# A change to a kernel

A Trainium2 kernel in raw Bass. Each change is traced through the code before it is run; then its result is given, and at the end why.

## The inputs

From the reference program:

~~~python
D_MODEL = 2048
BATCH = 1
SEQ = 256
DEPTH = 1
CHUNK = 64
Q_BLOCK = 128
MIX_WIDTH = D_MODEL
EPS = 1e-6
MLA_HEADS = 8
MLA_Q_LORA = 512
MLA_KV_LORA = 256
MLA_NOPE = 128
MLA_ROPE = 64
MLA_V = 128
ROPE_BASE = 10000.0
SB_HEADS = 8
SB_DIM = 64
FOX_HEADS = 8
FOX_DIM = 64
IN_SIZES = (MLA_Q_LORA, MLA_KV_LORA, MLA_ROPE, 3 * SB_HEADS * SB_DIM, 3 * FOX_HEADS * FOX_DIM, FOX_HEADS)
IN_WIDTH = MLA_Q_LORA + MLA_KV_LORA + MLA_ROPE + 3 * SB_HEADS * SB_DIM + 3 * FOX_HEADS * FOX_DIM + FOX_HEADS
OUT_SIZES = (MLA_HEADS * MLA_V, SB_HEADS * SB_DIM, FOX_HEADS * FOX_DIM)
D_FF = 4 * D_MODEL
kernel_name = 'hybrid_mla_stickbreak_fox_block'
_drawn_inputs = setup_inputs
def setup_inputs(seed: int = 0) -> dict:
    key = jax.random.key(seed)
    ks = jax.random.split(key, 20)
    n = jax.random.normal
    f32 = jnp.float32
    L, D = DEPTH, D_MODEL
    return {
        'x': n(ks[0], (BATCH, SEQ, D), f32),
        'c': n(ks[1], (BATCH, D), f32),
        'w_ada': n(ks[2], (L, D, 6 * D), f32) * (0.5 * D ** -0.5),
        'b_ada': n(ks[3], (L, 6 * D), f32) * 0.01,
        'norm_mix': 1.0 + 0.02 * n(ks[4], (L, D), f32),
        'w_in': n(ks[5], (L, D, IN_WIDTH), f32) * D ** -0.5,
        'q_norm': 1.0 + 0.02 * n(ks[6], (L, MLA_Q_LORA), f32),
        'w_uq': n(ks[7], (L, MLA_Q_LORA, MLA_HEADS * (MLA_NOPE + MLA_ROPE)), f32) * MLA_Q_LORA ** -0.5,
        'kv_norm': 1.0 + 0.02 * n(ks[8], (L, MLA_KV_LORA), f32),
        'w_ukv': n(ks[9], (L, MLA_KV_LORA, MLA_HEADS * (MLA_NOPE + MLA_V)), f32) * MLA_KV_LORA ** -0.5,
        'b_forget': 0.1 * n(ks[10], (L, FOX_HEADS), f32),
        'out_norm': 1.0 + 0.02 * n(ks[11], (L, MIX_WIDTH), f32),
        'w_out': n(ks[12], (L, MIX_WIDTH, D), f32) * MIX_WIDTH ** -0.5,
        'norm_ffn': 1.0 + 0.02 * n(ks[13], (L, D), f32),
        'w_ff1': n(ks[14], (L, D, D_FF), f32) * D ** -0.5,
        'w_ff2': n(ks[15], (L, D_FF, D), f32) * D_FF ** -0.5,
        'final_norm': 1.0 + 0.02 * n(ks[16], (D,), f32),
    }
def setup_inputs(seed=0):
    import zlib
    import numpy as np
    out = dict(_drawn_inputs(seed))
    spreads = {}
    factors = {'b_ada': 2.997,
     'norm_mix': 8.0,
     'q_norm': 8.0,
     'kv_norm': 8.0,
     'b_forget': 8.0,
     'out_norm': 21.845,
     'norm_ffn': 16.76,
     'final_norm': 24.563}
    for name, (base, spread) in spreads.items():
        noise = np.random.default_rng([zlib.crc32(name.encode()), seed]).standard_normal(out[name].shape)
        drawn = base * np.exp(spread * noise) if base else spread * noise
        out[name] = __import__('jax').numpy.asarray(drawn.astype(out[name].dtype))
    for name, factor in factors.items():
        out[name] = (out[name] * factor).astype(out[name].dtype)
    return out
~~~

## The kernel

This version passes the check below. Parts that the changes do not touch are left out, as marked.

~~~python
from contextlib import ExitStack
import numpy as np
import concourse.bass as bass
from concourse import mybir
P = 128
D, S, FF = 2048, 256, 8192
EPS = 1e-6
KT = D // P
H, QL, KVL, NOPE, ROPE, VD = 8, 512, 256, 128, 64, 128
DH = 64
CHUNK, ROPE_BASE = 64, 10000.0
MASKED = -1e30
BW = 512
UK = 2
UC = UK * BW
RING = 4
LOADS = 7
LAG = RING
U_IN = 8 * (KT // UK)
# ... lines 20 to 30 left out
ADA = 4
SH_A, SC_A, G_A, SH_M, SC_M, G_M = range(6)
PARTS = (1, 1, 2, 2, 2)
# ... lines 34 to 63 stand in the diff
USE_OUT = 42
USE_FFN = 46
# ... lines 66 to 70 left out
C_END = C_ID + P
K_ROT, K_COS, K_SIN, K_TRI, K_NEG, K_SEL, K_BF = np.cumsum([0, P, S, S, P, P, H]).tolist()
K_END = K_BF + 4 * P // 2
# ... lines 74 to 76 left out
AT_SB, AT_FX, AT_ML = 0, H, 2 * H
# ... lines 78 to 83 left out
def ada_at(t):
    if t < H:
        return range(A_X + 7 * t // 2, A_X + 7 * (t + 1) // 2)
    at = lambda i: A_X + 28 + 20 * min(15, i) // 15
    return range(at(t - H), at(t - H + 1))
def ada_out(j):
# ... lines 90 to 96 stand in the diff
            return at.enter_context(nc.sbuf_tensor(name, shape, dt))
        def sem(name):
            return ctx.enter_context(nc.semaphore(name))
        raw = sb("raw", [P, LOADS, UK, BW])
# ... lines 101 to 103 left out
        ada = sb("ada", [P, ADA, D // 2])
        c_rep = sb("c_rep", [P, D])
        tmp = sb("tmp", [P, 4, S])
        tmp2 = sb("tmp2", [P, 4, S])
        cols = sb("cols", [P, C_END])
        mod = sb("mod", [P, 6, KT])
# ... lines 110 to 112 left out
        half_sum = sb("half_sum", [P, 2])
        part_sum = sb("part_sum", [P, 6 * KT])
        rstd = sb("rstd", [P, 2, S])
        small = sb("small", [P, KT])
        row = sb("row", [P, 2, HEADS])
# ... lines 118 to 130 left out
        with ExitStack() as r:
            pT = sb("pT", [P, 8, S], F32, r)
# ... lines 133 to 135 left out
            v_sb = sb("v_sb", [P, 2, BW], F32, r)
            v_fx = sb("v_fx", [P, 2, BW], F32, r)
            consts = sb("consts", [P, K_END + 56], F32, r)
            with ExitStack() as v:
                xn = sb("xn", [P, KT, S], F32, v)
# ... lines 141 to 154 stand in the diff
        ident = cols[:, C_ID:C_ID + P]
        y0 = el[:, :, 0:S]
        fx, fl = tmp2[0:H, 3, :], tmp2[0:H, 2, :]
        packed = consts[:, K_BF:K_END].bitcast(BF16)
# ... lines 159 to 161 left out
        probs = [scratch(tmp)[:, i * 384:i * 384 + 384] for i in range(2)]
        ps = [ctx.enter_context(nc.psum_tensor(f"ps{i}", [P, 4, 512], F32)) for i in range(2)]
# ... lines 164 to 170 stand in the diff
        psum_ready = sem("psum_ready")
        psum_free = sem("psum_free")
        ada_done = sem("ada_done")
        silu_step = sem("silu_step")
        c_spread, c_kept = sem("c_spread"), sem("c_kept")
# ... lines 176 to 209 left out
        c_back = sem("c_back")
        result_ready = sem("result_ready")
# ... lines 212 to 218 stand in the diff
        def set_of(use):
            return quarters(split(use))
        latents = ps[0][:, 0:2, :]
        def in_use(p, b):
# ... lines 223 to 229 stand in the diff
            if b < 2:
                return pT[:, 4 * b:4 * b + 4, :]
            at = 4 * (b - 2) - (4 if b > V_BLOCKS[0] else 0)
            return qk[:, at:at + 4, :]
        def part_psum(b, use):
            return split(use) if b in V_BLOCKS else set_of(use)
        def ada_in_part(p, b):
# ... lines 237 to 253 stand in the diff
            return ps[0][:, 1, :] if pair < 4 else ps[0][:, pair % 2, :]
        @block.sync
        def _(sp):
            def load_unit(u):
                slot = u % LOADS
                if u >= LOADS:
                    sp.wait_ge(*lo_ready(u - LOADS))
# ... lines 261 to 298 stand in the diff
                    ahead += 1
                for _ in LAT_OF[t] if t < len(LAT_OF) else ():
                    load_unit(u)
                    u += 1
            load_unit(u)
# ... lines 304 to 314 left out
            for j in range(4):
                sp.wait_ge(result_ready, 4 * j + 4)
                src = (tmp, tmp2, sq, ssq)[j]
                sp.dma_start(out[:, 4 * j * S:(4 * j + 4) * S], scratch(src)).then_inc(ld_out, 16)
            sp.wait_ge(ld_out, 64)
        @block.scalar
        def _(sc):
            def hi(u):
                sc.wait_ge(raw_full[u % LOADS], 16 * (u // LOADS + 1))
# ... lines 324 to 336 left out
            def rough(n, halves=1):
                sc.wait_ge(mean_done, n)
                sc.activation(y0[:, 0:halves, :], rstd[:, 0:halves, :], ACT.Ln).then_inc(ln_step, 1)
                sc.wait_ge(ln_step, n)
                sc.activation(y0[:, 0:halves, :], y0[:, 0:halves, :], ACT.Exp, scale=-0.5).then_inc(root_done, 1)
            def mix_operand(j):
                sc.wait_ge(gain_ready, j + 1)
                sc.wait_ge(*((xn_first, j + 1) if j < 2 else (xn_rest, j // 2)))
                if j >= 2:
                    sc.wait_ge(op_lo, j - 1)
                else:
                    sc.wait_ge(psum_ready, READY_XS)
                for k in range(2):
                    ins = sc.activation(tmp[:, 2 * (j % 2) + k, :], xn[:, 2 * j + k, :], ACT.Identity,
                                        bias=mod[:, SH_A, 2 * j + k:2 * j + k + 1],
                                        scale=gain[:, 2 * j + k:2 * j + k + 1])
                ins.then_inc(t_done, 1)
                sc.wait_ge(t_done, j + 1)
                sc.activation(hT[:, 2 * j:2 * j + 2, 0, :], tmp[:, 2 * (j % 2):2 * (j % 2) + 2, :],
                              ACT.Copy).then_inc(op_hi, 1)
            def operand_hi(n, dst, bias):
                sc.wait_ge(t_ready, scaled(n) + 1)
                t = tmp[:, 2 * (n % 2):2 * (n % 2) + 2, :]
                if bias is None:
                    sc.activation(dst[:, :, 0, :], t, ACT.Copy).then_inc(op_hi, 1)
                else:
                    sc.activation(dst[:, 0, 0, :], t[:, 0, :], ACT.Identity, bias=bias[:, 0:1])
                    sc.activation(dst[:, 1, 0, :], t[:, 1, :], ACT.Identity, bias=bias[:, 1:2]).then_inc(op_hi, 1)
            sc.preload_act_table_set("natural_log_exp_and_others")
            sc.wait_ge(ld_cols, 16)
            sc.activation(c_act[:, :], cols[:, C_C:C_C + KT], ACT.Exp, scale=-1.0).then_inc(silu_step, 1)
# ... lines 368 to 375 stand in the diff
            u = RING
            for p, n in enumerate(PARTS):
                for b in range(BLOCKS):
                    for _ in range(n):
                        hi(u)
                        u += 1
                    if p == 0:
                        sc.wait_ge(unit_used, b + 1)
# ... lines 384 to 397 stand in the diff
                    elif b == 4:
                        sc.wait_ge(forget_step, 1)
                        sc.activation(fl, fx, ACT.Abs).then_inc(forget_step, 1)
                        sc.wait_ge(forget_step, 2)
                        sc.activation(fl, fl, ACT.Exp, scale=-1.0).then_inc(forget_step, 1)
                        sc.wait_ge(forget_step, 3)
# ... lines 404 to 411 stand in the diff
                        operand_hi(R_CQ + 2, lat[:, 4:6, :, :], None)
                    elif b == 7:
                        sc.wait_ge(part_done, 8 * p + 6)
                        sc.activation(qk[:, 8:12, :], qk[:, 8:12, :], ACT.Copy, scale=DH ** -0.5).then_inc(q_scaled, 1)
            dests = [q_nope[:, 0:4, :], q_nope[:, 4:8, :], rope_raw[:, :, :], k_nope[:, 0:4, :],
                     k_nope[:, 4:8, :], v_mla[:, :, 0:BW], v_mla[:, :, BW:2 * BW]]
            def read_latent(n):
                sc.wait_ge(unit_used, B_LAT + LAT_OF[n][-1] + 1)
                src = latents if n >= 5 else quarters(latents)
                sc.activation(dests[n], src, ACT.Copy, scale=(NOPE + ROPE) ** -0.5 if n < 3 else 1.0)\
                    .then_inc(latent_read, 1)
            def soft_parts(i):
# ... lines 424 to 431 left out
                sc.activation(e, e, ACT.Ln, bias=cols[:, C_ONE:C_ONE + 1]).then_inc(ln_done, 1)
            def stick_probs(i):
# ... lines 434 to 436 left out
                sc.activation(pt[:, i % 2, :], z_bank(i)[:, 0:3 * P], ACT.Exp).then_inc(stick_ready, 1)
            def soft_probs(j):
                p, at, s = probs[j % 2], soft_place(j), score_bank(j)
# ... lines 440 to 446 left out
                sc.activation(p[:, P:3 * P], s[:, P:3 * P], ACT.Exp, bias=mx[:, j, 1:2],
                              accum_out=row[:, 1, at:at + 1]).then_inc(probs_ready, 1)
# ... lines 449 to 466 left out
            def out_hi(pair):
                sc.wait_ge(out_turned, pair + 1)
                for k in range(2):
                    kt = (2 * pair + k + 8) % KT
# ... lines 471 to 474 left out
            for t in range(STEPS):
# ... lines 476 to 484 left out
                if t == 3:
                    sc.wait_ge(forget_step, 6)
                    sc.activation(foxG[32:32 + H, :], foxA[0:H, :], ACT.Copy, scale=-1.0).then_inc(neg_f_ready, 1)
# ... lines 488 to 507 left out
            out_hi(3)
            hi(B_OUT + LAG + 2)
            square_outputs(3)
# ... lines 511 to 517 stand in the diff
            out_hi(5)
            out_hi(6)
# ... lines 520 to 527 left out
            for j in range(8):
                if j == 0:
                    sc.wait_ge(ada_done, A_GM)
                operand_hi(R_FFN + j, hT[:, 2 * j:2 * j + 2, :, :], mod[:, SH_M, 2 * j:2 * j + 2])
            for half in range(2):
                base = B_FF + half * (U_FF1 + U_FF2)
                use1 = (USE_FF1A, USE_FF1B)[half]
                for it in range(4):
                    for b in range(2):
# ... lines 537 to 542 left out
                        sc.activation(act[:, 4 * b + 8 * it:4 * b + 8 * it + 4, 0, :], tmp2[:, :, :],
                                      ACT.Copy).then_inc(act_hi, 1)
# ... lines 545 to 561 left out
        def _(gp):
# ... lines 563 to 565 left out
            def lo(u):
                slot = u % RING
# ... lines 568 to 614 left out
            for n, at in enumerate((AT_SB, AT_FX)):
                gp.wait_ge(head_scaled, n + 1)
                for q in range(2):
                    o = o_tok[:, q, H * VD + n * BW:H * VD + (n + 1) * BW].rearrange("p (h d) -> p h d", d=DH)
                    gp.tensor_tensor(o, o, hss[:, q, at:at + H].unsqueeze(2).to_broadcast([P, H, DH]),
                                     ALU.mult).then_inc(normed, 1)
            for j in range(U_OUT - LAG):
                lo(B_OUT + LAG + j)
                if j == 8:
                    gp.memset(ssq[:, :, :], 0.0).then_inc(zeroed, 1)
# ... lines 625 to 628 left out
            gp.memset(ssq[:, :, :], 0.0).then_inc(zeroed, 1)
# ... lines 630 to 633 left out
        def _(ve):
            def lo(u):
                slot = u % RING
                ve.wait_ge(hi_done, u + 1)
                ve.tensor_tensor(w_lo[:, slot, :, :], raw[:, u % LOADS, :, :], w_hi[:, slot, :, :].bitcast(F32),
                                 ALU.subtract).then_inc(lo_vec, 1)
# ... lines 640 to 660 stand in the diff
                                        ALU.mult, ALU.add)
            def invert(n, halves=1):
                y, t, r = y0[:, 0:halves, :], tmp2[:, 0:halves, :], rstd[:, 0:halves, :]
                ve.wait_ge(root_done, n)
                ve.scalar_tensor_tensor(out=t, in0=y, scalar=-0.5, in1=y, op0=ALU.mult,
                                        op1=ALU.mult).then_inc(newton, 1)
                ve.wait_ge(newton, 2 * n - 3)
                ve.tensor_tensor(t, t, r, ALU.mult).then_inc(newton, 1)
                ve.wait_ge(newton, 2 * n - 2)
                ve.scalar_tensor_tensor(out=r, in0=t, scalar=1.5, in1=y, op0=ALU.add,
                                        op1=ALU.mult).then_inc(rstd_ready, 1)
                ve.wait_ge(rstd_ready, n)
            def make_gain(g, c, k0, n, last):
                ve.wait_ge(ada_done, last + 1)
                ve.tensor_tensor(gain[:, k0:k0 + n], mod[:, g, k0:k0 + n], cols[:, c + k0:c + k0 + n],
                                 ALU.mult).then_inc(gain_ready, 1)
# ... lines 677 to 700 left out
            def add_block(p, b):
                use, dst = in_use(p, b), part_dest(b)
# ... lines 703 to 705 left out
                ve.wait_ge(unit_used, 8 * PART_AT[p] + PARTS[p] * (b + 1))
                ve.tensor_tensor(dst, dst, part_psum(b, use), ALU.add).then_inc(part_done, 1)
                ve.wait_ge(part_done, 8 * p + b + 1)
                ve.sem_inc(psum_free, 1)
            def gate_block(use, used, step, blocks, blk, g, it):
                ve.wait_ge(unit_used, used + step * it)
                for n in range(4):
                    x = xT[:, blk + n, :]
                    ins = ve.scalar_tensor_tensor(out=x, in0=set_of(use)[:, n, :], scalar=mod[:, g, blk + n:blk + n + 1],
                                                  in1=x, op0=ALU.mult, op1=ALU.add).then_inc(x_new, 1)
# ... lines 716 to 719 left out
            for n, g in enumerate((SC_A, SC_M)):
                ve.tensor_scalar(plus_one[:, n * KT:(n + 1) * KT], cols[:, C_B + KT * g:C_B + KT * g + KT], 1.0, None,
                                 ALU.add).then_inc(one_added, 1)
            ve.wait_ge(silu_step, 1)
            den = small[:, 0:KT]
            ve.tensor_scalar(den, c_act[:, :], 1.0, None, ALU.add).then_inc(silu_step, 1)
            ve.wait_ge(silu_step, 2)
            ve.reciprocal(den, den).then_inc(silu_step, 1)
            ve.wait_ge(silu_step, 3)
# ... lines 729 to 735 stand in the diff
                ins.then_inc(gain_ready, 1)
            def mix_lo(j):
# ... lines 738 to 740 left out
            def latent_means():
# ... lines 742 to 748 left out
                ve.wait_ge(ld_const, 16)
                ve.tensor_tensor(sp[:, 0, 0:S], pT[:, T_KR, :], consts[:, K_COS:K_COS + S], ALU.mult).then_inc(kr_term, 1)
                ve.wait_ge(kr_turned, 1)
                ve.tensor_tensor(sp[:, 1, 0:S], banks[:, 1, 0:S], consts[:, K_SIN:K_SIN + S],
                                 ALU.mult).then_inc(kr_term, 1)
                ve.wait_ge(kr_term, 2)
                ve.sem_inc(psum_free, 1)
                ve.tensor_tensor(pT[:, T_KR, :], sp[:, 0, 0:S], sp[:, 1, 0:S], ALU.add).then_inc(rope_done, 1)
# ... lines 757 to 771 stand in the diff
            ve.wait_ge(rstd_ready, 1)
            for p, n in enumerate(PARTS):
                last = p + 1 == len(PARTS)
                for b in range(BLOCKS):
                    todo = list(ada_in_part(p, b))
# ... lines 777 to 787 left out
                    for a in todo[:1]:
                        ada_tile(a)
                    if not last:
                        if p == 0 and b == 6:
                            mix_lo(1)
                        if p and b == 4:
# ... lines 794 to 807 stand in the diff
                    if last and b == 3:
                        ve.tensor_scalar(fx, pT[0:H, T_F, :], cols[0:H, C_BF:C_BF + 1], None,
# ... lines 810 to 815 stand in the diff
                                        cols[:, C_QN + 2 * m:C_QN + 2 * m + 2], 0)
                    if p:
# ... lines 818 to 822 left out
            def softplus(i):
# ... lines 824 to 826 left out
                ve.scalar_tensor_tensor(out=sp[:, i % 2, :], in0=z_bank(i)[:, 0:3 * P], scalar=0.0,
                                        in1=el[:, i % 2, :], op0=ALU.max, op1=ALU.add).then_inc(softplus_done, 1)
            def soft_max(j):
                s = score_bank(j)
                ve.wait_ge(scores_done, H + j + 1)
# ... lines 832 to 838 stand in the diff
                                        (22, group_bank(4), 4 * VD, 2), (24, group_bank(5), 6 * VD, 2))[n]
                ve.wait_ge(out_ready, ready)
                ve.tensor_copy(o_tok[:, :, c:c + 2 * P].rearrange("p q (h d) -> p h q d", h=heads),
                               src.rearrange("p (h q d) -> p h q d", h=heads, q=2))\
                    .then_inc(out_read, 1)
            def sum_outputs(n):
                at, heads = ((AT_SB, 8), (AT_FX, 8), (AT_ML, 4), (AT_ML + 4, 4))[n]
                ve.wait_ge(out_squared, n + 1)
                ve.tensor_reduce(hss[:, :, at:at + heads],
                                 scratch(tmp2).rearrange("p (q h d) -> p q h d", q=2, h=heads), AX.X,
                                 ALU.add).then_inc(out_summed, 1)
            def head_mean(n, at, count, feats):
                h, r, t = hss[:, :, at:at + count], row[:, :, at:at + count], ht[:, :, at:at + count]
                ve.scalar_tensor_tensor(out=t, in0=r, scalar=EPS, in1=r, op0=ALU.mult,
                                        op1=ALU.mult).then_inc(head_step, 1)
                ve.wait_ge(head_step, n)
                return ve.scalar_tensor_tensor(out=h, in0=h, scalar=1.0 / feats, in1=t, op0=ALU.mult, op1=ALU.add)
            def head_newton(n, at, count):
                h, y, t = hss[:, :, at:at + count], hy[:, :, at:at + count], ht[:, :, at:at + count]
                ve.wait_ge(head_ln, (n // 4) * 2 + 2)
                ve.scalar_tensor_tensor(out=t, in0=y, scalar=-0.5, in1=y, op0=ALU.mult,
                                        op1=ALU.mult).then_inc(head_step, 1)
                ve.wait_ge(head_step, n + 1)
                ve.tensor_tensor(t, t, h, ALU.mult).then_inc(head_step, 1)
                ve.wait_ge(head_step, n + 2)
                ve.scalar_tensor_tensor(out=h, in0=t, scalar=1.5, in1=y, op0=ALU.add,
                                        op1=ALU.mult).then_inc(head_scaled, 1)
            def out_lo(pair):
                ve.wait_ge(op_hi, R_O + pair + 1)
                for k in range(2):
                    kt = (2 * pair + k + 8) % KT
# ... lines 870 to 932 left out
            ve.wait_ge(c_back, 1)
# ... lines 934 to 946 left out
            mean(USE_FFN, 1, 0, D).then_inc(mean_done, 1)
# ... lines 948 to 955 left out
            for half in range(2):
                base = B_FF + half * (U_FF1 + U_FF2)
                use1 = (USE_FF1A, USE_FF1B)[half]
                for it in range(8):
                    for j in range(8):
                        lo(base + LAG + 8 * it + j)
                        if half == 0 and j == 1 and it == 0:
                            ve.wait_ge(c_kept, 2)
                        if half == 0 and j % 2 == 1:
                            ada_tile(A_GM + 4 * it + j // 2)
                    n = 8 * half + it + 1
                    ve.wait_ge(relu_done, n)
                    if n > 1:
                        ve.wait_ge(act_lo, n - 1)
                    ve.scalar_tensor_tensor(out=tmp2[:, :, :], in0=set_of(use1 + it), scalar=0.0, in1=tmp[:, :, :],
                                            op0=ALU.max, op1=ALU.mult).then_inc(relu2, 1)
# ... lines 972 to 978 left out
                if half == 0:
                    ve.wait_ge(ada_done, A_END)
# ... lines 981 to 1001 left out
        def _(pe):
# ... lines 1003 to 1005 left out
            def unit(u, banks, rhs, kt0, ready, first, last):
                slot, low = u % RING, w_lo[:, u % RING, :, :]
# ... lines 1008 to 1023 left out
            def turned_unit(u, acc, lhs, kt0, ready, first, last):
                slot, low = u % RING, w_lo[:, u % RING, :, :]
                pe.wait_ge(*ready)
# ... lines 1027 to 1043 left out
            def residual_sums(use, bank, added, squares):
                s = ps[use % 2][:, bank, 0:S]
                pe.wait_ge(ssq_done, added)
                for k in range(4):
                    pe.matmul(s, ones, ssq[:, k, :], start=(k == 0), stop=False)
                for k in range(4):
                    pe.wait_ge(sq_done, squares + k + 1)
                    ins = pe.matmul(s, ones, sq[:, k, :], start=False, stop=(k == 3))
# ... lines 1052 to 1058 stand in the diff
            pe.wait_ge(silu_step, 4)
            for h in range(2):
                for k in range(8):
                    ins = pe.matmul(crep_ps[h][:, k * P:(k + 1) * P],
                                    c_act[:, 8 * h + k:8 * h + k + 1].to_broadcast([P, P]), ident,
                                    start=True, stop=True)
                ins.then_inc(c_spread, 1)
            for k in range(KT):
                if k % 4 == 0:
# ... lines 1068 to 1074 stand in the diff
                    product(8 * PART_AT[p] + n * b, n, in_use(p, b), hT, 2 * PART_AT[p],
                            lambda j: (op_lo, PART_AT[p] + j + 1), turned=b in V_BLOCKS)
                    if p + 1 == len(PARTS) and b == 3:
# ... lines 1078 to 1089 left out
                        pe.wait_ge(ld_const, 16)
                        pe.matmul(banks[:, 1, 0:S], consts[:, K_ROT:K_ROT + P], pT[:, T_KR, :], start=True,
                                  stop=True).then_inc(kr_turned, 1)
            def latent(n):
                if n:
                    pe.wait_ge(latent_read, n)
                else:
                    pe.wait_ge(psum_free, USE_OUT)
# ... lines 1098 to 1108 left out
            def stick_scores(i):
# ... lines 1110 to 1113 left out
                if i == 0:
                    pe.wait_ge(q_scaled, 1)
                    pe.wait_ge(psum_free, USE_OUT + 1)
                if i == 2:
                    pe.wait_ge(ada_done, A_X)
# ... lines 1119 to 1131 left out
            def weigh(o, p, v, d):
                pe.matmul(o[:, 0:d], p[:, 0:P], v[:, 0, :], start=True, stop=True)
                pe.matmul(o[:, d:2 * d], p[:, P:2 * P], v[:, 0, :], start=True, stop=False)
                return pe.matmul(o[:, d:2 * d], p[:, 2 * P:3 * P], v[:, 1, :], start=False, stop=True)
            def stick_weigh(i):
                pe.wait_ge(stick_ready, i + 1)
# ... lines 1138 to 1144 stand in the diff
                n, tile, r = j % H, j % H // 2, DH * (j % 2)
                if j < 2:
                    pe.wait_ge(stick_ready, H - 1 + j)
                    pe.wait_ge(q_scaled, 2)
                elif j == 2:
# ... lines 1150 to 1172 left out
            def soft_weigh(j):
                g, n, d = out_group(j), j % H, DH if j < H else VD
                v = v_fx if j < H else v_mla
                first = j % (4 if j < H else 2) == 0
                at = 0 if first else j % (4 if j < H else 2) * 2 * d
# ... lines 1178 to 1182 left out
            def out_turn(pair):
# ... lines 1184 to 1190 left out
                for k in range(2):
                    kt = (2 * pair + k + 8) % KT
# ... lines 1193 to 1249 left out
def shape_constants():
    c = np.zeros((P, K_END), np.float32)
    m = np.arange(P)
    low = m % ROPE < ROPE // 2
    c[m[low] + ROPE // 2, K_ROT + m[low]] = -1.0
    c[m[~low] - ROPE // 2, K_ROT + m[~low]] = 1.0
    inv = np.float32(ROPE_BASE) ** (-np.arange(0, ROPE, 2, dtype=np.float32) / np.float32(ROPE))
    ang = np.arange(S, dtype=np.float32)[None, :] * inv[m % (ROPE // 2)][:, None]
    c[:, K_COS:K_COS + S] = np.cos(ang)
    c[:, K_SIN:K_SIN + S] = np.sin(ang)
    q, k = m[:, None], m[None, :]
    c[:, K_TRI:K_TRI + P] = np.where(q >= k, -1.0, 0.0)
    c[:, K_NEG:K_NEG + P] = -1.0
    small = [np.eye(P)] + [np.where(allowed, 0.0, MASKED)
                           for allowed in (q < k, k <= q, k < (q // CHUNK + 1) * CHUNK)]
    halves = (np.concatenate(small, axis=1).astype(np.float32).view(np.uint32) >> 16).astype(np.uint16)
    c[:, K_BF:K_END] = np.ascontiguousarray(halves).view(np.float32)
    for n in range(H):
        c[[n, 32 + n], K_SEL + n] = 1.0
    return c
# ... lines 1270 to 1272 left out
def kernel(x, c, w_ada, b_ada, norm_mix, w_in, q_norm, w_uq, kv_norm, w_ukv, b_forget,
# ... lines 1274 to 1286 left out
    parts += [
        uq[:, :, :NOPE].reshape(QL, -1), uq[:, :, NOPE:].reshape(QL, -1),
        ukv[:, :, :NOPE].reshape(KVL, -1), ukv[:, :, NOPE:].reshape(KVL, -1), np.roll(a(w_out)[0], -H * VD, axis=0)]
    before_out = len(parts) - 1
    for h in range(2):
        parts += [w_ff1[:, h * FF // 2:(h + 1) * FF // 2], w_ff2[h * FF // 2:(h + 1) * FF // 2]]
    parts = [units_of(w) for w in parts]
# ... lines 1294 to 1300 stand in the diff
        v = feature_columns(v)
        cols[:, at:at + v.shape[1]] = v
    cols[:, C_C:C_C + D // P] = feature_columns(a(c)[0])
    cols[:H, C_BF] = a(b_forget)[0]
# ... lines 1305 to 1311 stand in the diff
    y = nc.dram_tensor("y", (P, KT * S), F32, kind="ExternalOutput").ap()
    hybrid_block(nc, *aps, y)
    r = run_bass_kernel_spmd(nc, [{f"in_{n}": v for n, v in arrays.items()}], core_ids=[0])
    got = r.results[0]["y"]
    return np.ascontiguousarray(got.reshape(P, KT, S).transpose(2, 1, 0).reshape(1, S, D))
~~~

## The check

Each version is built for the chip and then run in the instruction-level simulator with its race detector on. The run must end, and the outputs must be finite and agree with the reference within bounds. A version can fail by a data race, a semaphore race, a deadlock, NaN or inf, wrong values, a read of memory that it has not written, or a refusal by the build. The simulator fills memory that was never written with NaN and refuses most reads of bytes that still belong to an earlier tile. The race detector takes semaphore waits and drains, with what follows from them, as order. Queue order serves between TensorE's matmuls and transposes, except in the row-tile case below; on another engine it does not order a compute instruction's write after an earlier compute instruction's read, whatever the distance. It also counts as data races, when nothing orders them, two engines on one PSUM bank and 32-partition quadrant, reads included; two matmuls from different row tiles of one tiling mode into one bank and quadrant; and two Pool instructions in which different Q7 cores both read or both write the same 16 partitions, the cores being counted from each operand's start partition. A wait on an engine's compute instruction covers its earlier compute instructions. Most reads of SBUF or PSUM bytes last written under another tensor's name are refused, padding included.

## Change 1, to the kernel above

~~~diff
--- before.py
+++ after.py
@@ -34,30 +34,33 @@
 PART_AT = (0, 1, 2, 4, 6, 8)
 BLOCKS = 8
 V_BLOCKS = (4, 7)
-A_GA, A_SHM, A_SCM, A_GM, A_END = 64, 96, 128, 160, 192
+A_GA, A_SHM, A_SCM, A_GM, A_END = 32, 64, 96, 128, 160
+WHOLE = 4
 A_EARLY = 18
 A_X, A_OUT = A_GA + A_EARLY, A_GA + A_EARLY + 48
-WIDE = 7
-A_WIDE = A_GA - A_GA % WIDE
 def ada_of(a):
-    if A_GA <= a < A_GM:
-        m, half = (a - A_GA, 1) if a < A_X else (a - A_X, 0) if a < A_OUT else (a - A_OUT + A_EARLY, 1)
+    if a < A_GA:
+        return (SC_A, SH_A)[a % 2], a // 2, None
+    if a < A_GM:
+        m, half = (a - A_GA, 0) if a < A_X else (a - A_X, 1) if a < A_OUT else (a - A_OUT + A_EARLY, 0)
         return (G_A, SH_M, SC_M)[m // KT], m % KT, half
     pair, side, half = a // 4, a % 2, a % 4 // 2
-    if a < A_GA:
-        return (SC_A, SH_A)[side], pair, half
     return G_M, pair % 8 * 2 + side, half
 def ada_part(a):
     return a - A_GA if a < A_X else a - A_X if a < A_OUT else a - A_OUT + A_EARLY
 def ada_slot(a):
-    return a % WIDE if a < A_WIDE else (a - A_WIDE) % ADA
+    return a % WHOLE if a < A_GA else (a - A_GA) % ADA
 def ada_round(a):
-    return a // WIDE + 1 if a < A_WIDE else A_WIDE // WIDE + (a - A_WIDE) // ADA + 1
+    return a // WHOLE + 1 if a < A_GA else (a - A_GA) // ADA + 1
 def ada_before(a):
-    return a - WIDE if a < A_WIDE + ADA else a - ADA
-ADA_STOPS = ((8, 9, 10, 12, 14, 16, 17, 18, 19), (19, 21, 23, 25, 27, 29, 31, 32, 32),
-             (32, 35, 38, 41, 44, 46, 48, 48, 48), (48, 51, 54, 57, 60, 62, 64, 64, 64),
-             (64, 67, 70, 73, 75, 77, 78, 80, 82))
+    return a - WHOLE if a < A_GA else A_GA - WHOLE + (a - A_GA) // 2 if a < A_GA + ADA else a - ADA
+ADA_STOPS = ((4, 4, 5, 6, 7, 8, 8, 9, 10), (10, 11, 12, 12, 13, 14, 15, 16, 16),
+             (16, 17, 18, 20, 21, 22, 24, 24, 24), (24, 25, 26, 28, 29, 30, 32, 32, 32),
+             (32, 35, 38, 41, 43, 44, 46, 48, 50))
+def ada_ahead(u):
+    if u < 6:
+        return 3 + u
+    return min(8 + (8 * (u - 6) + 12) // 13, 16 + max(0, u - 18) // 2) if u < 51 else 32 + 3 * (u - 51) // 2
 USE_XS = 0
 USE_IN = 1
 USE_LST = 37
@@ -90,7 +93,7 @@
     at = lambda i: A_OUT + (A_GM - A_OUT) * min(25, max(0, i - 4)) // 25
     return range(at(j), at(j + 1))
 T_CQ, T_CKV, T_KR, T_F = 0, 4, 6, 7
-def hybrid_block(nc, xt_in, cols_in, consts_in, w_ada, weights, out):
+def hybrid_block(nc, xt_in, cols_in, consts_in, w_whole, w_ada, weights, out):
     ctx = ExitStack()
     with ctx:
         def sb(name, shape, dt=F32, at=ctx):
@@ -141,14 +144,16 @@
             o_tok = sb("o_tok", [P, 2, D], F32, r)
             with ExitStack() as v:
                 lat = sb("lat", [P, 6, 2, S], F32R, v)
+                pt = sb("pt", [P, 2, 3 * P], F32, v)
             with ExitStack() as v:
-                ada_more = sb("ada_more", [P, WIDE - ADA, D // 2], F32, v)
-                pt = sb("pt", [P, 2, 3 * P], F32, v)
+                ada_more = sb("ada_more", [P, 4, D // 2], F32, v)
                 el = sb("el", [P, 2, 3 * P], F32, v)
                 sp = sb("sp", [P, 2, 3 * P], F32, v)
         act = sb("act", [P, HALF, 2, S], F32R)
-        ssq = sb("ssq", [P, 4, S])
-        sq = sb("sq", [P, 4, S])
+        with ExitStack() as v:
+            sb("gap", [P, S], F32, v)
+            ssq = sb("ssq", [P, 4, S], F32, v)
+            sq = sb("sq", [P, 4, S], F32, v)
         squares = (tmp, tmp2, sq, qk[:, 0:4, :])
         rope_raw = tmp
         ones = cols[:, C_ONE:C_ONE + P]
@@ -164,7 +169,8 @@
         ld_cols, ld_const, ld_out = sem("ld_cols"), sem("ld_const"), sem("ld_out")
         ld_x = [sem(f"ld_x{i}") for i in range(4)]
         raw_full = [sem(f"raw_full{i}") for i in range(LOADS)]
-        ada_full = [sem(f"ada_full{i}") for i in range(WIDE)]
+        whole_full = [sem(f"whole_full{i}") for i in range(WHOLE)]
+        ada_full = [sem(f"ada_full{i}") for i in range(ADA)]
         hi_done = sem("hi_done")
         lo_pool, lo_vec = sem("lo_pool"), sem("lo_vec")
         unit_used = sem("unit_used")
@@ -212,7 +218,9 @@
         block = ctx.enter_context(nc.Block())
         def split(use):
             if USE_OUT <= use < USE_FFN:
-                return (ps[0][:, 2:4, :], ps[1][:, 0:2, :])[(use - USE_OUT) % 2]
+                return (ps[1][:, 2:4, :], ps[0][:, 2:4, :])[(use - USE_OUT) % 2]
+            if use < USE_OUT:
+                return ps[0][:, 2 * (use % 2):2 * (use % 2) + 2, :]
             return ps[use % 2][:, 0:2, :]
         def quarters(banks):
             return banks.rearrange("p b (h t) -> p (b h) t", h=2)
@@ -223,7 +231,8 @@
             return USE_IN + 8 * p + b + (1 if USE_IN + 8 * p + b >= USE_LST else 0)
         def lo_ready(u):
             return (lo_pool, u + 1) if u < B_FF else (lo_vec, u - B_FF + 1)
-        crep_ps = [ps[h][:, 2:4, :].rearrange("p b n -> p (b n)") for h in range(2)]
+        crep_all = ps[1][:, :, :].rearrange("p b n -> p (b n)")
+        crep_ps = [crep_all[:, h * D // 2:(h + 1) * D // 2] for h in range(2)]
         def part_dest(b):
             if b in V_BLOCKS:
                 return v_sb[:, :, :] if b == V_BLOCKS[0] else v_fx[:, :, :]
@@ -237,17 +246,21 @@
             return range(ADA_STOPS[p][b], ADA_STOPS[p][b + 1])
         def ada_room(a):
             slot = ada_slot(a)
-            return ada[:, slot, :] if slot < ADA else ada_more[:, slot - ADA, :]
+            if a >= A_GA:
+                return ada[:, slot, :]
+            return (ada if slot < 2 else ada_more)[:, slot % 2 * 2:slot % 2 * 2 + 2, :].rearrange("p s n -> p (s n)")
+        def ada_landed(a):
+            return (whole_full if a < A_GA else ada_full)[ada_slot(a)]
         def scaled(n):
             return n - 16 if n >= R_FFN else n - 8
         def z_bank(i):
-            return ps[1][:, i % 3, :]
+            return (ps[0][:, 2, :], ps[0][:, 3, :], ps[1][:, 0, :])[i % 3]
         def score_bank(j):
-            return (ps[1][:, 0, :], ps[1][:, 1, :], ps[0][:, 0, :])[j % 3]
+            return (ps[0][:, 2, :], ps[0][:, 3, :], ps[0][:, 0, :])[j % 3]
         def out_group(j):
             return j // 4 if j < H else 2 + (j - H) // 2
         def group_bank(g):
-            return ps[1][:, 2 + g % 2, :]
+            return ps[1][:, g % 2, :]
         def soft_place(j):
             return AT_FX + j
         def late_bank(pair):
@@ -261,38 +274,24 @@
                 sp.dma_start(raw[:, slot, :, :].rearrange("p k n -> p (k n)"),
                              weights[u, :, :]).then_inc(raw_full[slot], 16)
             def load_ada(a):
-                if a >= WIDE:
+                if a >= WHOLE:
                     sp.wait_ge(ada_done, ada_before(a) + 1)
-                sp.dma_start(ada_room(a), w_ada[a, :, :]).then_inc(ada_full[ada_slot(a)], 16)
+                sp.dma_start(ada_room(a), w_whole[a, :, :] if a < A_GA else w_ada[a - A_GA, :, :])\
+                    .then_inc(ada_landed(a), 16)
             sp.dma_start(cols[:, :], cols_in).then_inc(ld_cols, 16)
             load_ada(0)
             for b in range(4):
                 sp.dma_start(xT[:, 4 * b:4 * b + 4, :].rearrange("p k t -> p (k t)"),
                              xt_in[:, 4 * b * S:(4 * b + 4) * S]).then_inc(ld_x[b], 16)
-            for a in range(1, 7):
-                load_ada(a)
-            u, ahead = 0, 7
-            for _ in range(LOADS + 1):
-                load_unit(u)
-                u += 1
-                if ahead < WIDE + 5:
+            ahead = 1
+            for u in range(U_IN + LOADS + 1):
+                if u == 48:
+                    sp.dma_start(consts[:, 0:K_END], consts_in).then_inc(ld_const, 16)
+                while ahead < min(ada_ahead(u), A_X + ADA - 1):
                     load_ada(ahead)
                     ahead += 1
-            for p, n in enumerate(PARTS):
-                if p + 2 == len(PARTS):
-                    sp.dma_start(consts[:, 0:K_END], consts_in).then_inc(ld_const, 16)
-                for b in range(BLOCKS):
-                    stop = ada_in_part(p, b).stop
-                    room = stop + (WIDE if stop + WIDE <= A_WIDE else ADA) - 1
-                    for _ in range(n):
-                        if ahead < room:
-                            load_ada(ahead)
-                            ahead += 1
-                        load_unit(u)
-                        u += 1
-                    while ahead < room:
-                        load_ada(ahead)
-                        ahead += 1
+                load_unit(u)
+            u = U_IN + LOADS + 1
             for t in range(STEPS):
                 while ahead < ada_at(t).stop + ADA:
                     load_ada(ahead)
@@ -368,8 +367,8 @@
             for b in range(4):
                 sc.wait_ge(ld_x[b], 16)
                 sc.activation(squares[b][:, :, :], xT[:, 4 * b:4 * b + 4, :], ACT.Square).then_inc(sq_done, 1)
+            rough(1)
             hi(0)
-            rough(1)
             mix_operand(0)
             for u in range(1, RING):
                 hi(u)
@@ -384,14 +383,18 @@
                         sc.activation(part_dest(b), part_psum(b, in_use(0, b)), ACT.Copy).then_inc(part_done, 1)
                         sc.wait_ge(part_done, b + 1)
                         sc.sem_inc(psum_free, 1)
-                        if b == 5:
-                            mix_operand(1)
-                    elif p + 1 < len(PARTS):
-                        if b == 4:
-                            mix_operand(PART_AT[p + 1])
-                        if b == (6 if n == 1 else 7):
-                            mix_operand(PART_AT[p + 2] - 1)
-                    elif b == 3:
+                    if p == 0 and b == 5:
+                        mix_operand(1)
+                    if 1 <= p < len(PARTS) - 1 and b == 4:
+                        mix_operand(PART_AT[p + 1])
+                    if 1 <= p < len(PARTS) - 1 and b == (6 if n == 1 else 7):
+                        mix_operand(PART_AT[p + 2] - 1)
+                    if p == 2 and b < 2:
+                        h = b
+                        sc.activation(c_rep[:, h * D // 2:(h + 1) * D // 2], crep_ps[h], ACT.Copy).then_inc(c_kept, 1)
+                    if p + 1 < len(PARTS):
+                        pass
+                    elif b == 2:
                         sc.wait_ge(part_done, 8 * p + 2)
                         sc.activation(sq[:, :, :], pT[:, T_CQ:T_CQ + 4, :], ACT.Square).then_inc(sq_done, 1)
                         sc.activation(tmp2[:, 0:2, :], pT[:, T_CKV:T_CKV + 2, :], ACT.Square).then_inc(sq_done, 1)
@@ -404,8 +407,8 @@
                         sc.activation(fl, fl, ACT.Ln, bias=cols[0:H, C_ONE:C_ONE + 1]).then_inc(forget_step, 1)
                         sc.wait_ge(part_done, 8 * p + 3)
                         sc.activation(qk[:, 0:4, :], qk[:, 0:4, :], ACT.Copy, scale=DH ** -0.5).then_inc(q_scaled, 1)
+                        rough(2, halves=2)
                     elif b == 5:
-                        rough(2, halves=2)
                         operand_hi(R_CQ, lat[:, 0:2, :, :], None)
                         operand_hi(R_CQ + 1, lat[:, 2:4, :, :], None)
                     elif b == 6:
@@ -511,7 +514,7 @@
             hi(B_OUT + LAG + 3)
             head_rough(2, AT_ML, H)
             sc.wait_ge(c_kept, 2)
-            sc.activation(crep_ps[1], c_rep[:, D // 2:D], ACT.Copy).then_inc(c_back, 1)
+            sc.activation(crep_ps[0], c_rep[:, 0:D // 2], ACT.Copy).then_inc(c_back, 1)
             for j in range(4, 7):
                 hi(B_OUT + LAG + j)
             out_hi(4)
@@ -640,21 +643,23 @@
             def ada_tile(a):
                 room = ada_room(a)
                 g, kt, half = ada_of(a)
-                if A_GA <= a < A_GM:
+                if a < A_GA:
+                    first, last, part, c = True, True, None, crep_all
+                elif a < A_GM:
                     m = ada_part(a)
-                    second = a >= A_OUT or A_X <= a < A_X + A_EARLY
-                    part, c = part_sum[:, m:m + 1], crep_ps[half]
+                    last = a >= A_OUT or A_X <= a < A_X + A_EARLY
+                    first, part, c = not last, part_sum[:, m:m + 1], crep_ps[half]
                 else:
-                    second = half == 1
-                    part, c = half_sum[:, a % 2:a % 2 + 1], crep_ps[half] if a < A_GA else c_rep[:, half * D // 2:(half + 1) * D // 2]
+                    first, last = half == 0, half == 1
+                    part, c = half_sum[:, a % 2:a % 2 + 1], c_rep[:, half * D // 2:(half + 1) * D // 2]
                 bias = cols[:, C_B + KT * g + kt:C_B + KT * g + kt + 1] if g not in (SC_A, SC_M) else \
                     plus_one[:, kt:kt + 1] if g == SC_A else plus_one[:, KT + kt:KT + kt + 1]
-                ve.wait_ge(ada_full[ada_slot(a)], 16 * ada_round(a))
+                ve.wait_ge(ada_landed(a), 16 * ada_round(a))
                 if a >= 2:
                     ve.wait_ge(ada_done, a - 1)
                 ve.tensor_tensor_reduce(out=room, in0=room, scale=1.0,
-                                        scalar=part if second else bias, in1=c, op0=ALU.mult, op1=ALU.add,
-                                        accum_out=mod[:, g, kt:kt + 1] if second else part
+                                        scalar=bias if first else part, in1=c, op0=ALU.mult, op1=ALU.add,
+                                        accum_out=mod[:, g, kt:kt + 1] if last else part
                                         ).then_inc(ada_done, 1)
             def mean(use, bank, half, width):
                 return ve.tensor_scalar(rstd[:, half, :], ps[use % 2][:, bank, 0:S], 1.0 / width, EPS,
@@ -729,7 +734,7 @@
             ve.tensor_tensor(c_act[:, :], cols[:, C_C:C_C + KT], den, ALU.mult).then_inc(silu_step, 1)
             ve.wait_ge(one_added, 2)
             def mix_gain(j):
-                ve.wait_ge(ada_done, 8 * j + 8)
+                ve.wait_ge(ada_done, 4 * j + 4)
                 for k in range(2 * j, 2 * j + 2):
                     ins = ve.tensor_scalar(gain[:, k:k + 1], mod[:, SC_A, k:k + 1],
                                            cols[:, C_MIX + k:C_MIX + k + 1], None, ALU.mult)
@@ -757,15 +762,13 @@
             def normed_tiles(b):
                 ve.tensor_tensor(xn[:, 4 * b:4 * b + 4, :], xT[:, 4 * b:4 * b + 4, :],
                                  rstd[:, 0, :].unsqueeze(1).to_broadcast([P, 4, S]), ALU.mult).then_inc(xn_rest, 1)
-            ve.wait_ge(c_spread, 1)
+            ve.wait_ge(c_spread, 2)
             ada_tile(0)
-            ada_tile(1)
             ve.wait_ge(psum_ready, READY_XS)
             mean(USE_XS, 0, 0, D).then_inc(mean_done, 1)
             ve.wait_ge(mean_done, 1)
             ve.sem_inc(psum_free, 1)
-            ve.wait_ge(c_spread, 2)
-            for a in range(2, 8):
+            for a in range(1, 4):
                 ada_tile(a)
             mix_gain(0)
             mix_lo(0)
@@ -794,14 +797,11 @@
                             mix_lo(PART_AT[p + 1])
                         if p and b == 7:
                             mix_lo(PART_AT[p + 2] - 1)
-                    if p == 2 and b >= 6:
-                        h = b - 6
-                        ve.tensor_copy(c_rep[:, h * D // 2:(h + 1) * D // 2], crep_ps[h]).then_inc(c_kept, 1)
-                    if last and b == 5:
+                    if last and b == 6:
                         operand_lo(R_CQ, lat[:, 0:2, :, :], None)
                         operand_lo(R_CQ + 1, lat[:, 2:4, :, :], None)
                         scaled_pair(R_CQ + 2, pT[:, T_CKV:T_CKV + 2, :], cols[:, C_KVN:C_KVN + 2], 1)
-                    if last and b == 6:
+                    if last and b == 7:
                         operand_lo(R_CQ + 2, lat[:, 4:6, :, :], None)
                     for a in todo[1:]:
                         ada_tile(a)
@@ -810,6 +810,7 @@
                                          ALU.add).then_inc(forget_step, 1)
                     if last and b == 4:
                         latent_means()
+                    if last and b == 5:
                         invert(2, halves=2)
                         for m in range(2):
                             scaled_pair(R_CQ + m, pT[:, T_CQ + 2 * m:T_CQ + 2 * m + 2, :],
@@ -832,7 +833,7 @@
                 ve.tensor_reduce(mx[:, j, 0:1], s[:, 0:P], AX.X, ALU.max, negate=True).then_inc(max_done, 1)
                 ve.tensor_reduce(mx[:, j, 1:2], s[:, P:3 * P], AX.X, ALU.max, negate=True).then_inc(max_done, 1)
             def read_group(n):
-                ready, src, c, heads = ((4, ps[1][:, 3, :], H * VD, 4), (8, ps[1][:, 3, :], H * VD + 4 * DH, 4),
+                ready, src, c, heads = ((4, ps[1][:, 1, :], H * VD, 4), (8, ps[1][:, 1, :], H * VD + 4 * DH, 4),
                                         (12, group_bank(0), H * VD + H * DH, 4),
                                         (16, group_bank(1), H * VD + H * DH + 4 * DH, 4),
                                         (18, group_bank(2), 0, 2), (20, group_bank(3), 2 * VD, 2),
@@ -1052,7 +1053,7 @@
                 ins.then_inc(psum_ready, 1)
             def keep_warm(n):
                 for _ in range(n):
-                    pe.matmul(ps[1][:, 0, 0:S], pT[:, 0, 0:P], pT[:, 0, :], start=True, stop=True)
+                    pe.matmul(ps[0][:, 3, 0:S], pT[:, 0, 0:P], pT[:, 0, :], start=True, stop=True)
             pe.wait_ge(warm_ready, 1)
             keep_warm(4)
             pe.wait_ge(ld_cols, 16)
@@ -1068,7 +1069,7 @@
                     pe.wait_ge(sq_done, k // 4 + 1)
                 ins = pe.matmul(ps[0][:, 0, 0:S], ones, squares[k // 4][:, k % 4, :], start=(k == 0), stop=(k == KT - 1))
             ins.then_inc(psum_ready, 1)
-            pe.wait_ge(ada_done, 6)
+            pe.wait_ge(ada_done, 3)
             keep_warm(5)
             for p, n in enumerate(PARTS):
                 for b in range(BLOCKS):
@@ -1138,7 +1139,7 @@
                 if i == 4:
                     pe.wait_ge(out_read, 1)
                 at = i % 4 * 2 * DH
-                weigh(ps[1][:, 3, at:at + 2 * DH], pt[:, i % 2, :], v_sb[:, :, i * DH:(i + 1) * DH],
+                weigh(ps[1][:, 1, at:at + 2 * DH], pt[:, i % 2, :], v_sb[:, :, i * DH:(i + 1) * DH],
                       DH).then_inc(out_ready, 1)
             def soft_scores(j):
                 s = score_bank(j)
@@ -1294,7 +1295,9 @@
     parts[before_out] = parts[before_out][[8 * b + k for b, k in zip(OUT_BLOCK, OUT_K)]]
     weights = np.concatenate(parts)
     ada = a(w_ada)[0].T.reshape(6, KT, P, D)
-    ada = np.stack([ada[g, kt, :, half * (D // 2):(half + 1) * (D // 2)] for g, kt, half in map(ada_of, range(A_END))])
+    whole = np.stack([ada[g, kt] for g, kt, _ in map(ada_of, range(A_GA))])
+    ada = np.stack([ada[g, kt, :, half * (D // 2):(half + 1) * (D // 2)]
+                    for g, kt, half in map(ada_of, range(A_GA, A_END))])
     cols = np.zeros((P, C_END), f32)
     for at, v in ((C_B, a(b_ada)[0]), (C_MIX, a(norm_mix)[0]), (C_FFN, a(norm_ffn)[0]),
                   (C_OUT, a(out_norm)[0]), (C_FIN, final_norm), (C_QN, a(q_norm)[0]), (C_KVN, a(kv_norm)[0])):
@@ -1305,7 +1308,7 @@
     cols[:, C_ONE:C_ONE + P] = 1.0
     cols[:, C_ID:] = np.eye(P, dtype=f32)
     xt = a(x)[0].reshape(S, KT, P).transpose(2, 1, 0).reshape(P, -1)
-    arrays = {"xt": xt, "cols": cols, "consts": shape_constants(), "ada": ada, "weights": weights}
+    arrays = {"xt": xt, "cols": cols, "consts": shape_constants(), "whole": whole, "ada": ada, "weights": weights}
     arrays = {n: np.ascontiguousarray(v) for n, v in arrays.items()}
     nc = bacc.Bacc("TRN2", target_bir_lowering=False, num_devices=1, dynamic_dma_scratch_size=1024)
     aps = [nc.dram_tensor(f"in_{n}", v.shape, F32, kind="ExternalInput").ap() for n, v in arrays.items()]
~~~

### Trace

1. Hunks in order.
- Constants: A_GA goes 64→32, with WHOLE=4 full-width tiles for a<32. `ada_of`, `ada_slot`, `ada_round`, `ada_before`, `ADA_STOPS` change and `ada_ahead` is new.
- A `w_whole` input is added.
- SBUF: `ada_more` goes from 3 to 4 rows, `pt` moves beside `lat`, and a 1 KiB `gap` stands before `ssq`/`sq`.
- Semaphores: `whole_full`[4] and `ada_full`[4].
- PSUM: `split` for use<42 lies in ps[0]; `crep_all` fills all of ps[1]; `z_bank`, `score_bank` and `group_bank` move.
- `ada_room` and `ada_landed`; the SP load loop is rewritten.
- ACT: `rough(1)` moves, the `c_rep` copies arrive at p==2, b<2, and the latent steps are rescheduled; `c_back` now restores half 0.
- DVE: `ada_tile`, `mix_gain`, the `c_spread` wait, and the two `c_rep` copies removed.
- PE: `keep_warm` bank, its `ada_done` wait and the `stick_weigh` bank. Host: the arrays.

2. Do slots and rounds agree? Tiles 0..3 go to whole slots 0..3, round 1; tile 31 goes to slot 3, round 8. Slots 0 and 1 lie on `ada` rows 0-1 and 2-3. Tile 32 writes `ada` row 0, last read by tile 28; `ada_before(32)` = 28+0 = 28. Tiles 33, 34, 35 give 28, 29, 29, which match rows 1, 2, 3. From tile 36, a-4 applies. Whole loads count on `whole_full` and half loads on `ada_full`, each from round 1. `load_ada` waits on `ada_done` for the reader before reuse.

3. Can SP stall for ever? u=0 gives `ada_ahead`=3, so tiles 1 and 2 load. u=5 gives 8, so tile 7 waits for tile 3, which precedes every unit on DVE. u=18 gives min(20,16)=16, so tile 15 waits for tile 11 at (p=1,b=1), about unit 9, already loaded. u=57 gives 41, so tile 40 waits for tile 36 at (4,1), about unit 51. u=65 gives 53, so tile 52 waits for tile 48 at (4,7), and units through 63 are already loaded. No cycle appears in these trips.

4. SBUF. `lat` is 6·2·256·4 = 12288 bytes and `pt` adds 3072, ending at 15360. `ada_more` is 16384, so `el` and `sp` start beyond `pt`. The second group ends at 16384+6144=22528, against 21504 before: 1 KiB of growth, the size of `gap`. The full total cannot be formed. `lat` is written in p=4, whereas the last `ada_more` tile, 31, belongs to p=3; `operand_hi` waits on `t_ready`, raised by later DVE work.

5. Operands of the whole tile: `room` is [P,2048] in SBUF and `crep_all` is [P,2048] over four PSUM banks. Only one tensor input is in PSUM, which the Trainium skill allows for VectorE. `c_spread` ≥2 precedes tile 0, so all four banks hold c. Bias is the seed since `first` is true, and `accum_out` is `mod`. For half tiles, 32..49 use half 0, 50..67 finish half 1, 68..97 start half 1, and 98..127 finish half 0, consistent with `ada_of`.

6. `keep_warm` writes ps[0] bank 3; `mean(USE_XS, ...)` reads ps[0] bank 0. Use 1 then takes banks 2:4 on the same PE queue. Different banks separate the two engines here.

7. The moved copy. Before, DVE did `ve.tensor_copy(c_rep..., crep_ps[h])` on the same engine that reads crep in `ada_tile`, in banks no other engine was touching. Now ACT runs `sc.activation(c_rep[...], crep_ps[h], ACT.Copy).then_inc(c_kept, 1)` at p=2, b=0 and b=1. It reads ps[1] banks 0-1, then 2-3. At that time DVE runs tiles 16 (b=0), 17 (b=1), 18 and 19 (b=2), each with `c = crep_all`, all four banks, all partitions. The Trainium skill says that ScalarE and VectorE reading one bank and quadrant together raise a collision, reads against reads included. Is there an order?

8. Order from DVE to ACT. On ACT, `mix_operand(3)` at (1,6) waits `gain_ready` ≥4, and `mix_gain(3)` waits `ada_done` ≥16, so tiles 0..15 precede the copy. Next, `hi` runs for units 20 and 21 at (2,0), since u starts at RING=4 and 16 units came before. Those waits concern raw data and, at most, ring slots freed by units 16 and 17. Those units need operands 2 and 3 and free banks from part 1, not `mod` from tile 16. No printed ACT wait names `ada_done` 17.

9. Order from ACT to DVE. `ada_tile(16)` waits only on `ada_landed(16)` and `ada_done` ≥15. Its load waits for tile 12, so neither wait includes the copy. `c_kept` is awaited on DVE much later, at the FFN. The earliest indirect chain is `hi(22)`, after copy 0, then unit 22's use, then `add_block(2,3)`, which needs `unit_used` 16+2·4=24. Tiles 16 to 19 are issued before that. Lines 777 to 787 are hidden but untouched, and the printed waits leave tiles 16, 17 and 18 unordered with both copies.

10. Could the copy of half 1 fare better? It reads banks 2-3 after `hi(23)`, which again has no wait on tile 17 or 18, while `crep_all` spans those banks. The same overlap stands.

11. The remaining ps[1] reuse. `stick_scores` waits `ada_done` A_X at i==2 before `z_bank(2)` = ps[1] bank 0. By then half 0 is finished and the readers from tile 50 use half 1 in banks 2-3, apart from `group_bank` in 0-1. `c_back` restores half 0 into banks 0-1, and A_OUT onward reads it after `ve.wait_ge(c_back, 1)`. The even USE_OUT set is banks 2:4 of ps[1], freed at A_OUT. The waits of hidden lines there cannot be traced.

12. `mean` still selects `ps[use % 2]`, while `split(37)` is now ps[0][:,2:4]. If the hidden `latent_means` calls `mean(USE_LST, ...)`, the bank would disagree; the deciding lines are left out, so this is not counted.

13. Weighing: slots, rounds, loads and operands close. The ACT copies of `crep_ps` against DVE's `crep_all` reads in part 2 have no semaphore order on the printed lines and share PSUM banks and quadrants. That comes before any latent or attention doubt. The forecast is a data race by PSUM bank conflict.

Verdict before the run: it fails with a data race (chance of passing: 10 in 100).

### Result

The version failed with a data race.

~~~text
PsumBankConflict: PSUM bank conflict (core 0): Activation READ(ps1) and the earlier DVE READ(ps1) both use PSUM bank 4, partitions 0-31, and nothing orders them: the earlier instruction is DVE instruction #61 and engine Activation is only synchronized with DVE instructions through #58.
Prior Instruction I-3121 : DVE TENSOR_TENSOR_REDUCE wait:S[ada_done]>=15 out=[dt.float32@ada_set:[[4096, 128], [1, 2048]], dt.float32@mod_set+24:[[96, 128], [1, 1]]] in=[dt.float32@ada_set:[[4096, 128], [1, 2048]], dt.float32@ps1_set:[[2048, 128], [1, 2048]], dt.float32@plus_one_set+8:[[32, 128], [1, 1]], 1] isa_opcode=174 verify=True op_name=TENSOR_TENSOR_REDUCE rd1_en=True subdim=0 shape=CustomDveShape.TTSS imm2=0.0 row=1 perf_max=0 stateful=False 
Current Instruction I-1239 : ACT Activation out=[dt.float32@c_rep_set:[[2048, 128], [1, 1024]]] in=[dt.float32@ps1_set:[[2048, 128], [1, 1024]], 0, 1, 0] func=ActivationFunctionType.Copy  update:S[c_kept]++1
~~~

## Trying a fix

Steps 7 to 9 found it: I-3121, waiting `ada_done` 15, is tile 16; I-1239 copies half 0; bank 4 is ps[1] bank 0. Both copies need a place between tiles 15 and 16. For step 12's doubt, `mean` is changed too.

~~~diff
--- before.py
+++ after.py
@@ -390,7 +390,7 @@
                     if 1 <= p < len(PARTS) - 1 and b == (6 if n == 1 else 7):
                         mix_operand(PART_AT[p + 2] - 1)
-                    if p == 2 and b < 2:
-                        h = b
-                        sc.activation(c_rep[:, h * D // 2:(h + 1) * D // 2], crep_ps[h], ACT.Copy).then_inc(c_kept, 1)
+                    if p == 2 and b == 0:
+                        for h in range(2):
+                            sc.activation(c_rep[:, h * D // 2:(h + 1) * D // 2], crep_ps[h], ACT.Copy).then_inc(c_kept, 1)
                     if p + 1 < len(PARTS):
                         pass
@@ -656,4 +656,6 @@
                     plus_one[:, kt:kt + 1] if g == SC_A else plus_one[:, KT + kt:KT + kt + 1]
                 ve.wait_ge(ada_landed(a), 16 * ada_round(a))
+                if a == 16:
+                    ve.wait_ge(c_kept, 2)
                 if a >= 2:
                     ve.wait_ge(ada_done, a - 1)
@@ -663,5 +665,6 @@
                                         ).then_inc(ada_done, 1)
             def mean(use, bank, half, width):
-                return ve.tensor_scalar(rstd[:, half, :], ps[use % 2][:, bank, 0:S], 1.0 / width, EPS,
+                src = split(use) if use == USE_LST else ps[use % 2]
+                return ve.tensor_scalar(rstd[:, half, :], src[:, bank, 0:S], 1.0 / width, EPS,
                                         ALU.mult, ALU.add)
             def invert(n, halves=1):
~~~

`gain_ready` 4 puts tiles 0 to 15 before both copies, and `c_kept` 2 puts tile 16 after them. Before the copies ACT needs units 20 and 21 and at most unit 17's use, for which blocks through (1,7) suffice, so no wait cycle shows. The `mean` edit rests on left-out lines writing `split(USE_LST)`. The rescheduled latent steps and the moved attention banks may hide another fault. Chance of passing: 66 in 100.

The patched version passed the check.

The run bears out the order: tiles 0 to 15, both copies, tile 16. It cures the fault and keeps the copies on ACT; DVE now waits for them before tile 16, and the overlap so removed was the fault itself; not run on a chip. "Both copies need a place between tiles 15 and 16" is too narrow: a `ve.tensor_copy` after `ada_tile(0)` would also serve. The `mean` hunk guesses at left-out lines, was not run alone and is unproven.

## Why change 1 failed

The deciding rule is in the message and in the Trainium skill's PSUM page: two engines on one bank and quadrant collide, ScalarE and VectorE reads included. Before the change `ve.tensor_copy` made the copies on DVE, the engine that reads `crep_ps` in `ada_tile`, so no second engine was there. On a chip, overlapping reads would raise the error and mostly return wrong data; not run.

The trace in hindsight. Steps 7 to 9 decided it, and the message agrees with them.

Step 3 is false in "u=18 gives min(20,16)=16": the first term is 8 + (8·12+12)//13 = 8 + 8 = 16, so it is min(16,16). The load count does not change.

Step 12's doubt over `mean` and `split(37)` rested on left-out lines. The patched version changes `mean` for `USE_LST`. The `ps[1]` reuse of step 11 stands in the patched version. The copy of half 1, step 10, is not named in the message; the wait for `c_kept` 2 orders it along with the other.

To carry over. When a PSUM read is moved from one engine to another, list every instruction of the old engine that still uses those banks in the same quadrants, and find an order by semaphores, direct or through other engines, between each and the moved read; two reads by ScalarE and VectorE of one bank and quadrant also collide.
